# A change to a kernel

A Trainium2 kernel in raw Bass. Each change is traced through the code before it is run; then its result is given, and at the end why.

## The inputs

From the reference program:

~~~python
D_MODEL = 1024
BATCH = 1
SEQ = 2048
DEPTH = 1
DEC_BATCH = 8
DEC_SEQ = 8
PAST_LEN = 16384
PAGE_SIZE = 128
MIX_W = D_MODEL
N_HEADS_ATT = 8
N_KV_HEADS = 2
HEAD_DIM_ATT = 64
GQA_GROUP = N_HEADS_ATT // N_KV_HEADS
ATT_W = N_HEADS_ATT * HEAD_DIM_ATT
WINDOW = 128
ATT_BLOCK = WINDOW
NUM_BUCKETS = 32
MAX_DISTANCE = 128
N_HEADS_MLSTM = 4
DV_MLSTM = (MIX_W - ATT_W) // N_HEADS_MLSTM
DK_MLSTM = DV_MLSTM // 2
MLSTM_W = N_HEADS_MLSTM * DV_MLSTM
MLSTM_CHUNK = 64
D_FF = 4 * D_MODEL
EPS = 1e-6
SPLIT_SIZES = (ATT_W, N_KV_HEADS * HEAD_DIM_ATT, N_KV_HEADS * HEAD_DIM_ATT,
               N_HEADS_MLSTM * DK_MLSTM, N_HEADS_MLSTM * DK_MLSTM, MLSTM_W, MLSTM_W,
               2 * N_HEADS_MLSTM)
IN_COLS = sum(SPLIT_SIZES)
kernel_name = 'hymba_swa_sink_mlstm_decode_step'
_drawn_inputs = setup_inputs
def setup_inputs(seed: int = 0) -> dict:
    key = jax.random.key(seed)
    ks = jax.random.split(key, 24)
    f32 = jnp.float32
    nrm = lambda k, shape, scale: scale * jax.random.normal(k, shape, f32)
    win_cache = min(WINDOW, PAST_LEN)
    return {
        'x_prompt': nrm(ks[0], (BATCH, SEQ, D_MODEL), 1.0),
        'x_sample': nrm(ks[1], (DEC_BATCH, DEC_SEQ, D_MODEL), 1.0),
        'cache_k_win': nrm(ks[2], (DEPTH, DEC_BATCH, win_cache, N_KV_HEADS, HEAD_DIM_ATT), 1.0),
        'cache_v_win': nrm(ks[3], (DEPTH, DEC_BATCH, win_cache, N_KV_HEADS, HEAD_DIM_ATT), 1.0),
        'state_C': nrm(ks[4], (DEPTH, DEC_BATCH, N_HEADS_MLSTM, DK_MLSTM, DV_MLSTM), 0.3),
        'state_n': nrm(ks[5], (DEPTH, DEC_BATCH, N_HEADS_MLSTM, DK_MLSTM), 0.3),
        'state_m': 1.0 + nrm(ks[6], (DEPTH, DEC_BATCH, N_HEADS_MLSTM), 0.5),
        'rel_bias': nrm(ks[7], (NUM_BUCKETS, N_HEADS_ATT), 0.5),
        'norm_mix': 1.0 + nrm(ks[8], (DEPTH, D_MODEL), 0.02),
        'w_in': nrm(ks[9], (DEPTH, D_MODEL, IN_COLS), D_MODEL ** -0.5),
        'b_gates': jnp.concatenate([nrm(ks[10], (DEPTH, N_HEADS_MLSTM), 0.1),
                                    3.0 + nrm(ks[11], (DEPTH, N_HEADS_MLSTM), 0.1)], axis=-1),
        'attn_sinks': nrm(ks[12], (DEPTH, N_HEADS_ATT), 0.5),
        'norm_attn_out': 1.0 + nrm(ks[13], (DEPTH, ATT_W), 0.02),
        'norm_mlstm_out': 1.0 + nrm(ks[14], (DEPTH, MLSTM_W), 0.02),
        'w_out': nrm(ks[15], (DEPTH, MIX_W, D_MODEL), MIX_W ** -0.5),
        'norm_mlp': 1.0 + nrm(ks[16], (DEPTH, D_MODEL), 0.02),
        'w_up': nrm(ks[17], (DEPTH, D_MODEL, D_FF), D_MODEL ** -0.5),
        'w_down': nrm(ks[18], (DEPTH, D_FF, D_MODEL), D_FF ** -0.5),
        'norm_final': 1.0 + nrm(ks[19], (D_MODEL,), 0.02),
    }
def setup_inputs(seed=0):
    import zlib
    import numpy as np
    out = dict(_drawn_inputs(seed))
    spreads = {}
    factors = {'attn_sinks': 8.0,
     'norm_attn_out': 5.334,
     'norm_mlstm_out': 5.588,
     'norm_mlp': 3.784,
     'norm_final': 2.839}
    for name, (base, spread) in spreads.items():
        noise = np.random.default_rng([zlib.crc32(name.encode()), seed]).standard_normal(out[name].shape)
        drawn = base * np.exp(spread * noise) if base else spread * noise
        out[name] = __import__('jax').numpy.asarray(drawn.astype(out[name].dtype))
    for name, factor in factors.items():
        out[name] = (out[name] * factor).astype(out[name].dtype)
    return out
~~~

## The kernel

This version passes the check below. Parts that the changes do not touch are left out, as marked.

~~~python
import math
from contextlib import ExitStack
import concourse.bass as bass
from concourse import mybir
F32 = mybir.dt.float32
F32R = mybir.dt.float32r
ALU = mybir.AluOpType
ACT = mybir.ActivationFunctionType
AX_X = mybir.AxisListType.X
P = 128
D = 1024
KT = D // P
SEQ = 2048
DECB, DECT = 8, 8
NS = DECB * DECT
H, KVH, DH = 8, 2, 64
GQ = H // KVH
WIN = 128
HM, DK, DV = 4, 64, 128
FF = 4 * D
NBUCKET = 32
EPS = 1e-6
LEAST = -3e38
MASKED = -1e30
# ... lines 25 to 28 left out
BLK = TQ // P
# ... lines 30 to 65 left out
    def __init__(self, sem, per, first=0, extra=0):
        self.sem, self.per, self.first, self.extra = sem, per, first, extra
        self.n = 0
    def at(self, q, n):
        v = q * self.per + n + self.first + (self.extra if q > QI else 0)
        assert not isinstance(v, int) or v > 0
        return v
# ... lines 73 to 94 left out
def hymba_layer(nc, x_prompt, x_sample, cache_k_win, cache_v_win, state_C, state_n, state_m, rel_bias,
# ... lines 96 to 100 left out
    with ctx:
        def sb(name, shape, dt=F32, where=ctx):
            return where.enter_context(nc.sbuf_tensor(name, shape, dt))
        raw = [sb(f"w_raw{s}", [P, WMAX // 2]) for s in range(RAW)]
        w_hi = [sb(f"w_hi{b}", [P, WMAX], F32R) for b in range(UNIT_BUFS)]
        w_lo = [sb(f"w_lo{b}", [P, WMAX], F32R) for b in range(UNIT_BUFS)]
# ... lines 107 to 114 stand in the diff
        g_final = sb("g_final", [P, D])
        nsink = sb("nsink", [P, H])
        sink = sb("sink", [P, H])
        bgate = sb("bgate", [P, 2 * HM])
        kk = sb("kk", [P, 2, P + TMAX])
        vv = sb("vv", [P, BLK + 2, KVH, DH + 1])
        Cst = sb("Cst", [P, 2, 2, DV + 1])
        mp = sb("mp", [HM, BLK + 1])
# ... lines 123 to 131 stand in the diff
        knew = sb("knew", [NS, KVH * DH])
        ms = sb("ms", [HM, 2, DECB])
        sinkc = sb("sinkc", [P, 4])
        nsinkc = sb("nsinkc", [P, 4])
        phase = ExitStack()
        zT = sb("zT", [P, 8, TMAX], where=phase)
        vm = sb("vm", [P, BLK, HM, DV + 1], where=phase)
        om = sb("om", [P, BLK, HM * DV], where=phase)
        DT = sb("DT", [P, HM, P], where=phase)
        ST = sb("ST", [P, HM, P], where=phase)
        ib = sb("ib", [P, 2, P], where=phase)
        qI = sb("qI", [P, 2, P], where=phase)
        kw = sb("kw", [P, HM, DK], where=phase)
        hm = sb("hm", [P, HM, DV], where=phase)
        og = sb("og", [P, HM, DV], where=phase)
        Mrow, grow, brow, Mrel = (t[0:HM, :, :] for t in (DT, ST, hm, og))
        both = sb("both", [P, 2, 4 * P], where=phase)
        ogain, osq = both[:, 0, :], both[:, 1, :]
        osum = sb("osum", [P, NS], where=phase)
        vms = sb("vms", [NS, HM, DV + 1], where=phase)
        oms = sb("oms", [NS, HM, DV], where=phase)
        phase.close()
        phase = ExitStack()
        u_hi = [sb(f"u_hi{b}", [P, 4, TMAX], F32R, phase) for b in range(2)]
        u_lo = [sb(f"u_lo{b}", [P, 4, TMAX], F32R, phase) for b in range(2)]
        relu = sb("relu", [P, 2, TMAX], where=phase)
# ... lines 158 to 164 stand in the diff
        ones_col = vv[:, :, :, DH]
        s_pt = flat(PT)[:, 0:1024].rearrange("p (n k) -> p n k", n=4)
        kwm = flat(PT)[:, 1024:2048].rearrange("p (b c) -> p b c", b=4)
# ... lines 168 to 182 left out
        zs = slice(TQ, TMAX)
        ps = [ctx.enter_context(nc.psum_tensor(f"ps{b}", [P, 512], F32)) for b in range(8)]
        bias_line = nc.dram_tensor("bias_line", [H, 3 * P], F32, kind="Internal").ap()
        bias_dram = nc.dram_tensor("bias_rows", [H, P, 3 * P], F32, kind="Internal").ap()
        def signal(name, per, first=0, extra=0):
            return Signal(ctx.enter_context(nc.semaphore(name)), per, first, extra)
# ... lines 189 to 231 left out
        m_out, m_add, ib_ok, d_ok = signal("m_out", BLK), signal("m_add", BLK), signal("ib_ok", BLK), signal("d_ok", BLK)
        s_out, s_ok = signal("s_out", BLK), signal("s_ok", BLK)
        k_out, kw_ok = signal("k_out", BLK), signal("kw_ok", BLK)
# ... lines 235 to 241 stand in the diff
         s_p_ok, s_ptout, s_ptv, s_pta, s_o, s_os, s_on, s_osq, s_osum, s_oss, s_kwm, s_c, s_cok, s_new, s_res, s_nst, s_gread,
         s_mix_vec, s_mix_act, s_split, s_nin, s_nout, s_ncopy) = (
            signal("s_" + n, 0) for n in (
                "in bias0 ck msk cs rows rowsok rrows cols ccols kout kok sout nmax sum "
# ... lines 246 to 271 left out
        def _(sp):
            sp.dma_start(square[:, :, :], c_square).then_inc(first_in.sem, 16)
# ... lines 274 to 353 left out
        def ahead(j):
            return P, j % 2, slice(j * P, (j + 1) * P)
        def ahead_stats(b, k):
            return st[:, 224 + 4 * k + 2 * b:226 + 4 * k + 2 * b]
        def sx_stat(k):
            return st[0:NS, 148 + k:149 + k]
        def sink_share(j):
# ... lines 361 to 366 stand in the diff
        def _(pool):
            pool.wait_ge(bias_vec.sem, bias_vec.at(0, 1))
            pool.dma_start(bias_line, bias_by_distance).then_inc(bias_moved.sem, 16)
            pool.wait_ge(bias_moved.sem, bias_moved.at(0, 16))
            pool.dma_start(bias_dram, bias_line.unsqueeze(1).broadcast_to([H, P, 3 * P])).then_inc(bias_moved.sem, 16)
# ... lines 372 to 381 left out
                        src = bass.AP(attn_sinks.tensor, n // 2 * GQ, [[1, GQ], [0, DECT], [1, 1]])
                        pool.dma_start(sinkc[b4 * 32:(b4 + 1) * 32, n:n + 1], src).then_inc(s_in.sem, 16)
            def lines(q):
# ... lines 385 to 392 stand in the diff
            pool.wait_ge(h_sq.sem, h_sq.at(QI, BLK))
            pool.memset(s_bias, MASKED).then_inc(s_bias0.sem, 1)
            with nc.allow_non_contiguous_dma("n, and short rows of the bias"):
                for h in range(H):
                    g, par = h // GQ, h % 2
                    pool.dma_start(qs[g * DH:(g + 1) * DH, :, h % GQ, :], zT[par * DH:(par + 1) * DH, h // 2, zs].rearrange("p (b t) -> p b t", b=DECB)).then_inc(s_in.sem, 16)
                pool.wait_ge(s_bias0.sem, s_bias0.at(0, 1))
                W3 = 3 * P
                for g in range(KVH):
                    for half in range(2):
                        for b4 in range(4):
                            rs = slice(b4 * 32, (b4 + 1) * 32)
                            at = g * GQ * P * W3 + P - 1
                            src = bass.AP(bias_dram.tensor, at, [[P * W3, GQ], [W3 - 1, DECT], [1, P]])
                            pool.dma_start(s_bias[rs, 2 * g + half, 0:P], src).then_inc(s_in.sem, 16)
                            src = bass.AP(bias_dram.tensor, at + P, [[P * W3, GQ], [W3 - 1, DECT], [1, DECT]])
                            c = P + (half * 4 + b4) * DECT
                            pool.dma_start(s_bias[rs, 2 * g + half, c:c + DECT], src).then_inc(s_in.sem, 16)
# ... lines 411 to 417 left out
                for par in range(2):
                    rs = slice(par * DK, (par + 1) * DK)
                    pool.dma_start(Cs[rs, :, 0:DV], state_C[0].rearrange("b h d e -> (b h) d e").rearrange("(n g) d e -> g d n e", g=2)[par]).then_inc(s_cs.sem, 16)
# ... lines 421 to 424 left out
                pool.dma_start(vwin_sample[0, :, WIN - DECT:WIN], vv[0:NS, BLK + 1, :, 0:DH]).then_inc(fin_out.sem, 16)
                pool.wait_ge(s_os.sem, s_os.at(0, 1))
                for g in range(KVH):
                    pool.dma_start(osn[(1 - g) * DH:(2 - g) * DH, 2 * g:2 * g + 2, :], osg[g * DH:(g + 1) * DH, 1 - g:GQ:2, :]).then_inc(s_on.sem, 16)
# ... lines 429 to 431 left out
                for par in range(2):
                    rs = slice(par * DK, (par + 1) * DK)
                    pool.dma_start(C_sample[0].rearrange("b h d e -> (b h) d e").rearrange("(n g) d e -> g d n e", g=2)[par], Cs[rs, :, 0:DV]).then_inc(s_res.sem, 16)
# ... lines 435 to 445 left out
            pool.dma_start(kwin_prompt[0, 0].rearrange("t g d -> t (g d)"), kwin[:, :]).then_inc(fin_out.sem, 16)
            pool.dma_start(vwin_prompt[0, 0], vv[:, BLK, :, 0:DH]).then_inc(fin_out.sem, 16)
# ... lines 448 to 451 left out
        def _(eng):
# ... lines 453 to 493 left out
            def square_tile(q, last, n):
                NT = BLK + 1 if last else BLK
                R = NS if n == BLK else P
# ... lines 497 to 501 left out
            def high_tile(q, n):
                R = NS if n == BLK else P
# ... lines 504 to 515 left out
            def final_square(q, n):
                NT = BLK + 1
                R = NS if n == BLK else P
# ... lines 519 to 523 left out
            def store_y(q, j, src):
                R = NS if j == BLK else P
# ... lines 526 to 555 left out
            def high_ahead(q, b):
                for j in (2 * b, 2 * b + 1):
                    R, _, cs = ahead(j)
                    for m in range(2):
                        eng.wait_ge(nx_gained.sem, nx_gained.at(q, 2 * j + m + 1))
                        eng.activation(a_hi[:, 4 * m:4 * m + 4, cs], tmp_tile(m)[:, 0:4 * R].rearrange("p (k t) -> p k t", k=4), ACT.Copy).then_inc(nx_high.sem, 1)
# ... lines 562 to 571 left out
            def quarter(q, last):
# ... lines 573 to 584 left out
                for u in range(U_T):
# ... lines 586 to 601 left out
                    if 4 in FM_TILES[u]:
                        for g in range(2):
                            eng.wait_ge(fm_read.sem, fm_read.at(q, 5 * NNI))
                            eng.dma_start(kk[g * DH:(g + 1) * DH, 1, P:P + TQ], kk[(1 - g) * DH:(2 - g) * DH, 0, P:P + TQ]).then_inc(swapped.sem, 16)
# ... lines 606 to 624 left out
                for j in range(BLK):
                    cs = slice(j * P, (j + 1) * P)
                    for h in range(H):
                        if h % GQ == 0:
                            eng.wait_ge(negmax.sem, negmax.at(q, 2 * j + h // GQ + 1))
                        own = wide[:, h, :] if q or j else wide[:, h, P:2 * P]
                        exp(own, own, bias=st[:, 64 + h:65 + h]).then_inc(exp_ok.sem, 1)
# ... lines 632 to 652 left out
                for j in range(BLK):
                    cs = slice(j * P, (j + 1) * P)
                    high_part(q, j + 1, a_hi[:, 0:4, cs], zT[:, 0:4, cs])
                o, plan = 0, o_plan(last)
                for j in range(BLK):
                    eng.wait_ge(m_out.sem, m_out.at(q, j + 1))
                    if j:
                        eng.wait_ge(qi_ok.sem, qi_ok.at(q, j))
                    if j > 1:
# ... lines 662 to 668 stand in the diff
                    if j == 0:
                        guess_rsqrt(q, 1, st[:, 96:96 + BLK], st[:, 104:104 + BLK])
                    eng.wait_ge(m_add.sem, m_add.at(q, j + 1))
                    eng.wait_ge(c_cols.sem, c_cols.at(q, 3))
                    for h in range(HM):
                        ins = exp(DT[:, h, :], DT[:, h, :], bias=cols[:, 1, j, h:h + 1])
# ... lines 675 to 773 left out
            def sample_act(step):
# ... lines 775 to 779 left out
                elif step == "columns":
                    eng.wait_ge(s_cols.sem, s_cols.at(0, 1))
# ... lines 782 to 786 left out
                    for par in range(2):
                        rs = slice(par * DK, (par + 1) * DK)
# ... lines 789 to 841 left out
        def _(eng):
# ... lines 843 to 849 left out
            def tt(out, a, b, op):
                return eng.tensor_tensor(out, a, b, op)
            def refine(q, n, v, y, out, tmp, ready=None):
# ... lines 853 to 862 left out
                eng.tensor_scalar(tmp, tmp, -0.5, 1.5, ALU.mult, ALU.add).then_inc(vec.sem, 1)
# ... lines 864 to 869 left out
            def scale_tile(q, n, sq, root):
                R = NS if n == BLK else P
                v, y, tmp, out = (st[0:R, c + n:c + n + 1] for c in (8, 16, 140, 132))
                eng.wait_ge(ssq.sem, ssq.at(q, sq))
                eng.tensor_scalar(v, st[0:R, n:n + 1], 1.0 / D, EPS, ALU.mult, ALU.add).then_inc(vec.sem, 1)
# ... lines 875 to 882 left out
                eng.scalar_tensor_tensor(out, tmp, 1.5, y, ALU.add, ALU.mult).then_inc(vec.sem, 1)
                eng.wait_ge(vec.sem, vec.next(q))
            def norm_tile(q, last, n):
                R = NS if n == BLK else P
# ... lines 887 to 890 left out
            def low_tile(q, n):
                R = NS if n == BLK else P
# ... lines 893 to 896 left out
            def final_norm(q):
                eng.wait_ge(ssq.sem, ssq.at(q, 2 * BLK))
                eng.tensor_scalar(st[:, 8:8 + BLK], st[:, 0:BLK], 1.0 / D, EPS, ALU.mult, ALU.add).then_inc(var.sem, 1)
# ... lines 900 to 903 left out
            def final_tile(q, n):
                R = NS if n == BLK else P
# ... lines 906 to 916 left out
            def gates(q, R, tiles, absd):
                nt = tiles.stop - tiles.start
                tt(gz[0:R, tiles, :], gz[0:R, tiles, :], bgate[0:R, :].unsqueeze(1).broadcast_to([R, nt, 2 * HM]), ALU.add).then_inc(vec.sem, 1)
# ... lines 920 to 940 left out
            def stabilise(q, n, w, before, buffers, rel, out, ready):
# ... lines 942 to 950 left out
                tt(out(64), grow, Mrow[:, :, w - 1:w].broadcast_to([HM, n, w]), ALU.subtract).then_inc(ready.sem, 1)
# ... lines 952 to 959 left out
            def stabilise(q, n, w, before, buffers, rel, out, ready):
# ... lines 961 to 969 left out
                tt(out(64), grow, Mrow[:, :, w - 1:w].broadcast_to([HM, n, w]), ALU.subtract).then_inc(ready.sem, 1)
# ... lines 971 to 973 left out
            def running_max(q):
# ... lines 975 to 977 left out
                for j in range(BLK):
                    eng.scalar_tensor_tensor(mp[:, j + 1:j + 2], Mrow[:, j, P - 1:P], mp[:, j:j + 1], brow[:, j, P - 1:P], ALU.max, ALU.add).then_inc(vec.sem, 1)
# ... lines 980 to 982 left out
            def sample_vec(step):
# ... lines 984 to 992 left out
                if step == "maximum":
# ... lines 994 to 1001 left out
                    tt(ms[:, 1, :], buffers[0][:, :, w - 1], buffers[2][:, :, w - 1], ALU.add).then_inc(s_rrows.sem, 1)
# ... lines 1003 to 1008 left out
                elif step == "scores":
                    eng.wait_ge(s_sout.sem, s_sout.at(0, 1))
                    for m in range(4):
                        at = m % 2 * 256
                        eng.tensor_tensor_reduce(s_p[:, m, :], ps[2 + m // 2][:, at:at + 192], s_bias[:, m, :], 1.0, LEAST, ALU.add, ALU.max, st[:, 124 + m:125 + m]).then_inc(vec.sem, 1)
# ... lines 1014 to 1017 left out
                    tt(st[:, 80:84], st[:, 64:68], sinkc[:, :], ALU.add).then_inc(s_esa.sem, 1)
                    eng.wait_ge(s_ib.sem, s_ib.at(0, 1))
                    tt(DT[0:NS, :, 0:NS], ps[4][0:NS, 0:HM * NS].rearrange("p (h t) -> p h t", h=HM), smask[:, 0, :].unsqueeze(1).broadcast_to([NS, HM, NS]), ALU.add).then_inc(s_dadd.sem, 1)
# ... lines 1021 to 1028 left out
                    tt(kw[0:NS, :, :], ps[6][0:NS, 128:384].rearrange("p (h d) -> p h d", h=HM), cols[0:NS, 2, 0, :].unsqueeze(2).broadcast_to([NS, HM, DK]), ALU.mult).then_inc(s_kw.sem, 1)
# ... lines 1030 to 1032 left out
                    for par in range(2):
                        own = lambda t: t[0:NS, :, 0:NS].rearrange("p (i r) t -> p r i t", r=2)[:, par]
# ... lines 1035 to 1038 left out
                    tt(st[:, 88:92], st[:, 72:76], st[:, 80:84], ALU.add).then_inc(vec.sem, 1)
# ... lines 1040 to 1052 left out
                elif step == "heads":
# ... lines 1054 to 1065 left out
                    tt(og[0:NS, :, :], oms[:, :, :], st[0:NS, 112:116].unsqueeze(2).broadcast_to([NS, HM, DV]), ALU.mult).then_inc(vec.sem, 1)
# ... lines 1067 to 1073 left out
                    for g in range(KVH):
                        rs = slice(g * DH, (g + 1) * DH)
# ... lines 1076 to 1085 left out
                elif step == "mix":
                    eng.wait_ge(s_hsq.sem, s_hsq.at(0, 1))
                    eng.tensor_reduce(st[0:NS, 100:104], og[0:NS, :, :], AX_X, ALU.add).then_inc(vec.sem, 1)
                    eng.wait_ge(vec.sem, vec.next(q))
                    eng.tensor_scalar(st[0:NS, 104:108], st[0:NS, 100:104], 1.0 / DV, EPS, ALU.mult, ALU.add).then_inc(s_mix_vec.sem, 1)
                    eng.wait_ge(s_osq.sem, s_osq.at(0, 1))
                    eng.tensor_reduce(osum[:, 0:NS], osq[:, 0:4 * NS].rearrange("p (i t) -> p t i", i=4), AX_X, ALU.add).then_inc(s_osum.sem, 1)
                    tt(og_att, osn, gains[:, 1, 0:4].unsqueeze(2).broadcast_to([P, 4, NS]), ALU.mult).then_inc(s_mix_vec.sem, 1)
                elif step == "scales":
# ... lines 1095 to 1097 left out
                    eng.tensor_scalar(st[0:NS, 96:97], ps[7][0:NS, 0:1], 1.0 / (H * DH), EPS, ALU.mult, ALU.add).then_inc(s_mix_vec.sem, 1)
                    eng.wait_ge(s_mix_vec.sem, s_mix_vec.at(0, 1))
                    refine(q, 1, st[0:NS, 104:108], st[0:NS, 108:112], st[0:NS, 108:112], st[0:NS, 140:144], s_mix_act)
                    tt(hm[0:NS, :, :], hm[0:NS, :, :], st[0:NS, 108:112].unsqueeze(2).broadcast_to([NS, HM, DV]), ALU.mult).then_inc(s_hn.sem, 1)
# ... lines 1102 to 1105 left out
                elif step == "last":
                    eng.wait_ge(s_hout.sem, s_hout.at(0, 1))
                    tt(og_mem, ps[6][:, 0:4 * NS].rearrange("p (k t) -> p k t", k=4), gains[:, 1, 4:8].unsqueeze(2).broadcast_to([P, 4, NS]), ALU.mult).then_inc(s_mix_vec.sem, 1)
                    eng.wait_ge(s_mix_act.sem, s_mix_act.at(0, 4))
                    tt(a_lo[:, 4:8, zs], og_mem, a_hi[:, 4:8, zs].bitcast(F32), ALU.subtract).then_inc(s_split.sem, 1)
            def scale_ahead(q, b):
                eng.wait_ge(nx_ssq.sem, nx_ssq.at(q, 2 * b + 2))
                eng.tensor_scalar(ahead_stats(b, 1), ahead_stats(b, 0), 1.0 / D, EPS, ALU.mult, ALU.add).then_inc(nx_var.sem, 1)
# ... lines 1114 to 1121 left out
                eng.scalar_tensor_tensor(y, tmp, 1.5, y, ALU.add, ALU.mult).then_inc(nx_vec.sem, 1)
# ... lines 1123 to 1129 left out
            def take_ahead(q, b):
                def low(n):
                    j, m = divmod(n, 2)
                    _, _, cs = ahead(j)
                    eng.wait_ge(nx_high.sem, nx_high.at(q, n + 1))
                    tt(a_lo[:, 4 * m:4 * m + 4, cs], tmp_tile(m).rearrange("p (k t) -> p k t", k=4), a_hi[:, 4 * m:4 * m + 4, cs].bitcast(F32), ALU.subtract).then_inc(nx_split.sem, 1)
# ... lines 1136 to 1144 left out
            def sample_scale():
                eng.wait_ge(sx_act.sem, sx_act.at(0, SX_SSQ))
                eng.tensor_scalar(sx_stat(1), sx_stat(0), 1.0 / D, EPS, ALU.mult, ALU.add).then_inc(sx_vec.sem, 1)
# ... lines 1148 to 1155 left out
                eng.scalar_tensor_tensor(y, tmp, 1.5, y, ALU.add, ALU.mult).then_inc(sx_vec.sem, 1)
# ... lines 1157 to 1170 left out
            def score_max(q, j):
                if j:
                    eng.wait_ge(pt_out.sem, pt_out.at(q, 4 * j))
                for h in range(H):
# ... lines 1175 to 1178 left out
                    if q or j:
                        eng.tensor_tensor_reduce(wide[:, h, :], ps[b][:, at:at + 2 * P], bias[:, h, :], 1.0, LEAST, ALU.add, ALU.max, mx).then_inc(sc_read.sem, 1)
                    else:
                        eng.tensor_tensor_reduce(wide[:, h, P:2 * P], ps[b][:, at + P:at + 2 * P], bias[:, h, P:2 * P], 1.0, LEAST, ALU.add, ALU.max, mx).then_inc(sc_read.sem, 1)
# ... lines 1183 to 1188 left out
                tt(sink_share(j), st[:, 64:72], sink[:, :], ALU.add).then_inc(es_arg.sem, 1)
            def divide(q, j):
# ... lines 1191 to 1193 left out
                for g in range(KVH):
                    eng.wait_ge(o_out.sem, o_out.at(q, 2 * j + g + 1))
                    tt(den[:, g, :], values_at(g)[:, :, DH], es[:, g, :], ALU.add).then_inc(den_ok.sem, 1)
# ... lines 1197 to 1202 left out
                on = ogain[:, :].rearrange("p (g h d) -> p g h d", g=KVH, h=GQ)
                for g in range(KVH):
                    ins = tt(on[:, g], values_at(g)[:, :, 0:DH], den[:, g, :].unsqueeze(2).broadcast_to([P, GQ, DH]), ALU.mult)
# ... lines 1206 to 1212 left out
            def take_values(q, j):
                eng.wait_ge(on_out.sem, on_out.at(q, j + 1))
                tt(zT[:, 0:4, j * P:(j + 1) * P], ps[7][:, :].rearrange("p (i t) -> p i t", i=4), gains[:, 1, 0:4].unsqueeze(2).broadcast_to([P, 4, P]), ALU.mult).then_inc(gained.sem, 1)
# ... lines 1216 to 1222 stand in the diff
            def weigh(q, j):
                eng.wait_ge(s_out.sem, s_out.at(q, j + 1))
                eng.wait_ge(d_ok.sem, d_ok.at(q, j + 1))
                for par in range(2):
                    own = lambda t: t[:, :, :].rearrange("p (i r) t -> p r i t", r=2)[:, par]
                    ins = tt(own(ST), ps[5 + 2 * par][:, 0:2 * P].rearrange("p (i t) -> p i t", i=2), own(DT), ALU.mult)
                ins.then_inc(s_ok.sem, 1)
                eng.wait_ge(s_ok.sem, s_ok.at(q, j + 1))
            def heads(q, j):
# ... lines 1232 to 1245 left out
                tt(og[:, :, :], om4, st[:, 112:116].unsqueeze(2).broadcast_to([P, HM, DV]), ALU.mult).then_inc(vec.sem, 1)
# ... lines 1247 to 1250 left out
            def update_state(q, j):
                eng.wait_ge(c_out.sem, c_out.at(q, j + 1))
                for i in range(2):
                    at = 116 + 2 * (j % 2) + i
                    for par in range(2):
                        rs = slice(par * DK, (par + 1) * DK)
# ... lines 1257 to 1262 left out
            def gain_heads(q, NT, j):
# ... lines 1264 to 1266 left out
                tt(og4, ps[2 + j % 2][:, :].rearrange("p (i t) -> p i t", i=4), gains[:, 1, 4:8].unsqueeze(2).broadcast_to([P, 4, P]), ALU.mult).then_inc(gained.sem, 1)
            def low_heads(q, NT, j):
                cs = slice(j * P, (j + 1) * P)
                eng.wait_ge(gained.sem, gained.at(q, BLK + j + 1))
                low_part(q, BLK + j + 1, a_lo[:, 4:8, cs], ogain[:, :].rearrange("p (k t) -> p k t", k=4), a_hi[:, 4:8, cs])
            def quarter(q, last):
# ... lines 1273 to 1306 left out
                def op_step(o):
# ... lines 1308 to 1317 left out
                    if i < 2:
                        eng.scalar_tensor_tensor(xs, src, st[0:R, 24 + j:25 + j], xs, ALU.mult, ALU.add).then_inc(op_read.sem, 1)
                    else:
                        if o == 2 * NT:
                            eng.wait_ge(op_read.sem, op_read.at(q, o))
                        tt(xs, src, xs, ALU.add).then_inc(op_read.sem, 1)
# ... lines 1324 to 1380 left out
                eng.tensor_scalar(st[:, 96:96 + BLK], st[:, 100:100 + BLK], 1.0 / (H * DH), EPS, ALU.mult, ALU.add).then_inc(var.sem, 1)
                eng.wait_ge(gained.sem, gained.at(q, BLK))
                for j in range(BLK):
                    cs = slice(j * P, (j + 1) * P)
# ... lines 1385 to 1390 left out
                for j in range(BLK):
# ... lines 1392 to 1397 left out
                    tt(kw[:, :, :], ps[6][:, 0:HM * DK].rearrange("p (h d) -> p h d", h=HM), cols[:, 2, j, :].unsqueeze(2).broadcast_to([P, HM, DK]), ALU.mult).then_inc(kw_ok.sem, 1)
                    if j == BLK - 1:
                        eng.wait_ge(h_sq.sem, h_sq.at(q, BLK - 1))
                        eng.tensor_scalar(st[:, 176:188], st[:, 160:172], 1.0 / DV, EPS, ALU.mult, ALU.add).then_inc(var.sem, 1)
# ... lines 1402 to 1423 left out
                eng.tensor_scalar(st[:, 188:192], st[:, 172:176], 1.0 / DV, EPS, ALU.mult, ALU.add).then_inc(var.sem, 1)
# ... lines 1425 to 1427 left out
                if last:
# ... lines 1429 to 1438 left out
                    eng.tensor_copy(kwin[:, :], ps[6][:, 0:P]).then_inc(kwin_vec.sem, 1)
# ... lines 1440 to 1479 left out
                def step(kind, c, half, u, i):
# ... lines 1481 to 1509 left out
                    else:
                        eng.wait_ge(dn_read.sem, dn_read.at(q, 2 * NT * c))
                        for n, (j, R) in enumerate(tiles):
# ... lines 1513 to 1515 left out
                            tt(xs, xs, ps[4 + n % 4][0:R, :], ALU.add).then_inc(dn_read.sem, 1)
# ... lines 1517 to 1528 left out
            for t, v in ((mp, 0.0), (Cst, 0.0), (kk, 0.0), (vv, 0.0), (rows, 0.0), (st, 1.0), (gz, 0.0)):
                eng.memset(t[(slice(None),) * len(t.shape)], v).then_inc(setup.sem, 1)
# ... lines 1531 to 1534 left out
            eng.memset(bias[NBUCKET:NBUCKET + 1, 4, 0:H], MASKED).then_inc(setup.sem, 1)
# ... lines 1536 to 1553 left out
        def _(eng):
# ... lines 1555 to 1570 left out
            def turn(q, n):
                R = NS if n == BLK else P
# ... lines 1573 to 1597 left out
            def scores(q, j):
                cs = slice(j * P, (j + 1) * P)
                eng.wait_ge(pt_vec.sem, pt_vec.at(q, 2 * j))
                eng.wait_ge(pt_act.sem, pt_act.at(q, 2 * j))
                for h in range(H):
                    g, par = h // GQ, h % 2
                    rs = slice(par * DH, (par + 1) * DH)
# ... lines 1605 to 1608 left out
            def turn_probs(q, j):
                for b in range(4):
                    g, half = b // 2, b % 2
                    eng.wait_ge(exp_ok.sem, exp_ok.at(q, H * j + GQ * (g + 1)))
                    for hh in range(GQ):
                        ins = eng.transpose(ps[turned_at(b)][:, hh * P:(hh + 1) * P], wide[:, GQ * g + hh, half * P:(half + 1) * P], ident[:, :])
                    ins.then_inc(pt_out.sem, 1)
            def values(q, j):
# ... lines 1617 to 1620 left out
                for g in range(KVH):
# ... lines 1622 to 1625 left out
            def turn_values(q, j):
                eng.wait_ge(on_ok.sem, on_ok.at(q, j + 1))
                for i in range(4):
                    ins = eng.transpose(ps[7][:, i * P:(i + 1) * P], ogain[:, i * P:(i + 1) * P], ident[:, :])
                ins.then_inc(on_out.sem, 1)
            def relate(q, NT, j):
                cs = slice(j * P, (j + 1) * P)
                if j:
                    eng.wait_ge(m_add.sem, m_add.at(q, j))
# ... lines 1635 to 1648 stand in the diff
                else:
                    eng.wait_ge(on_ok.sem, on_ok.at(q, BLK))
                for i in range(2):
                    ins = eng.transpose(ps[6][:, i * P:(i + 1) * P], zT[:, 6 + i, j * P:(j + 1) * P], ident[:, :])
# ... lines 1653 to 1666 left out
            def state_sums(q, j):
                eng.wait_ge(kw_ok.sem, kw_ok.at(q, j + 1))
                for h in range(HM):
                    i, par = h // 2, h % 2
                    ins = eng.matmul(ps[6][par * DK:(par + 1) * DK, i * (DV + 1):(i + 1) * (DV + 1)], kw[:, h, :], vm[:, j, h, :], start=True, stop=True)
                ins.then_inc(c_out.sem, 1)
            def turn_heads(q, NT, j):
# ... lines 1674 to 1677 left out
                for h in range(HM):
                    ins = eng.transpose(ps[2 + j % 2][:, h * P:(h + 1) * P], om[:, j, h * DV:(h + 1) * DV], ident[:, :])
                ins.then_inc(h_out.sem, 1)
            def sample_pe(o):
                if o == 0:
                    eng.wait_ge(dn_read.sem, dn_read.at(QM, 0))
                    eng.wait_ge(s_msk.sem, s_msk.at(0, 16 * 2))
                    eng.transpose(ps[6][:, 0:2 * DECB], n_in, ident[0:2 * DECB, 0:2 * DECB]).then_inc(s_nin.sem, 1)
                    out = ps[4][0:HM, 0:NS]
                    eng.matmul(out, gz[0:NS, BLK, 0:HM], ident[0:NS, 0:NS], start=True, stop=False)
                    eng.matmul(out, lf[0:NS, BLK, :], smask[:, 2, :], start=False, stop=True)
                    eng.matmul(ps[5][0:HM, 0:NS], lf[0:NS, BLK, :], smask[:, 1, :], start=True, stop=True).then_inc(s_rows.sem, 1)
                    eng.wait_ge(s_ck.sem, s_ck.at(0, 16))
                    for b in range(DECB):
                        ins = eng.transpose(ps[2 + b // 4][:, (b % 4) * P:(b % 4 + 1) * P], ck[:, b, :], ident[:, :])
# ... lines 1693 to 1699 stand in the diff
                    eng.wait_ge(s_kok.sem, s_kok.at(0, 1))
                    eng.wait_ge(s_in.sem, s_in.at(0, S_IN))
                    for half in range(2):
                        for g in range(KVH):
                            rs = slice(g * DH, (g + 1) * DH)
                            bank, at = ps[2 + g], half * 256
                            for b4 in range(4):
                                b = half * 4 + b4
                                eng.matmul(bank[b4 * 32:(b4 + 1) * 32, at:at + P], qs[rs, b, :, :].rearrange("p h t -> p (h t)"), ckT[rs, b, :], start=True, stop=True)
                                ins = eng.matmul(bank[b4 * 32:(b4 + 1) * 32, at + P:at + P + NS], qs[rs, b, :, :].rearrange("p h t -> p (h t)"), kk[rs, 0, P + TQ:P + TMAX], start=True, stop=True)
                    ins.then_inc(s_sout.sem, 1)
                    for h in range(HM):
                        i, par = h // 2, h % 2
                        rs = slice(par * DK, (par + 1) * DK)
                        ins = eng.matmul(ps[5 + 2 * par][0:NS, i * NS:(i + 1) * NS], zT[rs, 6 + i, zs], zT[rs, 4 + i, zs], start=True, stop=True)
                    ins.then_inc(s_tout.sem, 1)
                elif o == 2:
                    eng.wait_ge(s_ccols.sem, s_ccols.at(0, 3))
                    for i in range(2):
                        eng.transpose(ps[6][0:NS, P + i * P:P + (i + 1) * P], zT[:, 6 + i, zs], ident[:, :])
                    eng.transpose(ps[6][0:NS, 3 * P:4 * P], kk[:, 0, P + TQ:P + TMAX], ident[:, :]).then_inc(s_k2.sem, 1)
                elif o in (3, 4):
# ... lines 1722 to 1733 left out
                    for par in range(2):
                        rs = slice(par * DK, (par + 1) * DK)
# ... lines 1736 to 1746 left out
                    else:
                        eng.wait_ge(s_ptv.sem, s_ptv.at(0, 1))
                        eng.wait_ge(s_pta.sem, s_pta.at(0, 1))
                        for g in range(KVH):
                            rs = slice(g * DH, (g + 1) * DH)
# ... lines 1752 to 1770 left out
                elif o == 7:
                    eng.wait_ge(s_cok.sem, s_cok.at(0, DECB))
                    eng.transpose(ps[6][0:2 * DECB, 0:P], Cs[:, :, DV], ident[:, :]).then_inc(s_nout.sem, 1)
                    eng.wait_ge(s_osum.sem, s_osum.at(0, 1))
                    eng.wait_ge(s_h.sem, s_h.at(0, 1))
                    eng.matmul(ps[7][0:NS, 0:1], osum[:, 0:NS], ones[:, 0:1], start=True, stop=True).then_inc(s_oss.sem, 1)
# ... lines 1777 to 1782 left out
            def quarter(q, last):
# ... lines 1784 to 1846 left out
                for j in range(BLK):
# ... lines 1848 to 1850 left out
                    if j == 0:
                        eng.wait_ge(lf_ok.sem, lf_ok.at(q, 1))
                        for i in range(BLK):
                            eng.transpose(ps[6][0:HM, i * P:(i + 1) * P], gz[:, i, 0:HM], ident[:, :])
                            ins = eng.matmul(ps[7][0:HM, i * P:(i + 1) * P], lf[:, i, :], triu[:, :], start=True, stop=True)
# ... lines 1856 to 1865 left out
                        eng.wait_ge(g_read.sem, g_read.at(q, 1))
                    values(q, j)
                    if j == BLK - 1:
                        tm_step(o + 2)
# ... lines 1870 to 1876 stand in the diff
                turn_values(q, BLK - 1)
                eng.wait_ge(c_cols.sem, c_cols.at(q, 3))
                eng.wait_ge(tm_read.sem, tm_read.at(q, 4 * NTI))
                relate(q, NT, 0)
# ... lines 1881 to 1895 left out
                if last:
# ... lines 1897 to 1902 left out
                    eng.transpose(ps[6][:, 0:P], kk[:, 0, TQ:TQ + P], ident[:, :]).then_inc(kwin_ps.sem, 1)
# ... lines 1904 to 1988 left out
_OUTS = [(1, SEQ, D), (DECB, DECT, D), (1, 1, WIN, KVH, DH), (1, 1, WIN, KVH, DH), (1, 1, HM, DK, DV),
         (1, 1, HM, DK), (1, 1, HM), (1, DECB, WIN, KVH, DH), (1, DECB, WIN, KVH, DH),
         (1, DECB, HM, DK, DV), (1, DECB, HM, DK), (1, DECB, HM)]
# ... lines 1992 to 2003 stand in the diff
        d = 2 * P - 1 - n
        if not 0 <= d <= WIN:
            row = NBUCKET
        elif d < exact:
            row = d
        else:
            row = min(exact + int(math.log(d / exact) / math.log(128 / exact) * (NBUCKET - exact)), NBUCKET - 1)
        bucket[row, n] = 1.0
    s = np.arange(NS)
    same = s[:, None] // DECT == s[None, :] // DECT
    causal = same & (s[:, None] <= s[None, :])
    sample = np.zeros((NS, 200), np.float32)
    sample[:, 0:64] = np.where(causal, 0.0, MASKED)
    sample[:, 64:128] = causal
    sample[:, 128:192] = -sample[:, 64:128]
    sample[:, 192:200] = s[:, None] // DECT == np.arange(DECB)[None, :]
    return {"c_square": square, "c_bucket": bucket, "c_sample": sample}
# ... lines 2021 to 2036 left out
~~~

## The check

Each version is built for the chip and then run in the instruction-level simulator with its race detector on. The run must end, and the outputs must be finite and agree with the reference within bounds. A version can fail by a data race, a semaphore race, a deadlock, NaN or inf, wrong values, a read of memory that it has not written, or a refusal by the build. The simulator fills memory that was never written with NaN and refuses most reads of bytes that still belong to an earlier tile. The race detector takes semaphore waits and drains, with what follows from them, as order. Queue order serves between TensorE's matmuls and transposes, except in the row-tile case below; on another engine it does not order a compute instruction's write after an earlier compute instruction's read, whatever the distance. It also counts as data races, when nothing orders them, two engines on one PSUM bank and 32-partition quadrant, reads included; two matmuls from different row tiles of one tiling mode into one bank and quadrant; and two Pool instructions in which different Q7 cores both read or both write the same 16 partitions, the cores being counted from each operand's start partition. A wait on an engine's compute instruction covers its earlier compute instructions. Most reads of SBUF or PSUM bytes last written under another tensor's name are refused, padding included.

## Change 1, to the kernel above

~~~diff
--- before.py
+++ after.py
@@ -107,8 +107,8 @@
         a_hi = sb("a_hi", [P, KT, TMAX], F32R)
         a_lo = sb("a_lo", [P, KT, TMAX], F32R)
         x1 = sb("x1", [P, BLK + 1, D])
-        square = sb("square", [P, 5, P])
-        ident, triu, ntriu, cmask, ones = (square[:, i, :] for i in range(5))
+        square = sb("square", [P, 4, P])
+        ident, triu, cmask, ones = (square[:, i, :] for i in range(4))
         bias = sb("bias", [P, H, 2 * P])
         g_mlp = sb("g_mlp", [P, D])
         gains = sb("gains", [P, 2, KT])
@@ -123,9 +123,9 @@
         wide = sb("wide", [P, H, 2 * P])
         PT = sb("PT", [P, 4, 4 * P])
         st = sb("st", [P, 240])
-        rows = sb("rows", [96, BLK, P])
-        kwin = sb("kwin", [P, KVH * DH])
-        Mline = sb("Mline", [3 * 32 + 1, HM * P])
+        rows = sb("rows", [P, BLK, P])
+        kwin = rows[:, 0, :]
+        Mline = sb("Mline", [DK + 1, BLK, 2, P])
         gz = sb("gz", [P, BLK + 1, 2 * HM])
         lf = sb("lf", [P, BLK + 1, HM])
         cols = sb("cols", [P, 3, BLK, HM])
@@ -158,7 +158,7 @@
         usq = sb("usq", [P, 2, TMAX], where=phase)
         phase.close()
         eps_col = st[:, 146:147]
-        srow = Mline[0:HM, 0:5 * NS].rearrange("p (i t) -> p i t", i=5)
+        srow = Mline[0:HM, :, :, :].rearrange("p j i t -> p (j i t)")[:, 0:5 * NS].rearrange("p (i t) -> p i t", i=5)
         def flat(t):
             return t[(slice(None),) * len(t.shape)].rearrange("p a b c -> p (a b c)" if len(t.shape) == 4 else "p a b -> p (a b)")
         s_p = flat(wide)[:, 0:768].rearrange("p (n k) -> p n k", n=4)
@@ -235,7 +235,7 @@
         qi_ok, n_out = signal("qi_ok", BLK), signal("n_out", BLK)
         c_out, c_ok = signal("c_out", BLK), signal("c_ok", BLK, 1)
         h_ok, h_sq, hn_ok, h_out = signal("h_ok", BLK), signal("h_sq", BLK), signal("hn_ok", BLK), signal("h_out", BLK)
-        m_line = signal("m_line", 16 * BLK)
+        m_line = signal("m_line", 16 * HM)
         carried = signal("carried", 2, 1)
         (s_in, s_bias0, s_ck, s_msk, s_cs, s_rows, s_rowsok, s_rrows, s_cols, s_ccols, s_kout, s_kok, s_sout, s_nmax, s_sum,
          s_esa, s_esok, s_mout, s_ib, s_dadd, s_d, s_tout, s_k2, s_st, s_q, s_kw, s_h, s_hsq, s_hn, s_hout,
@@ -361,6 +361,8 @@
             return st[:, 72 + 8 * (j % 2):80 + 8 * (j % 2)]
         def values_at(g):
             return ps[7 - g][:, 0:GQ * (DH + 1)].rearrange("p (h e) -> p h e", h=GQ)
+        def max_at(par):
+            return ps[5 + 2 * par][:, 2 * P:4 * P]
         def tmp_tile(n):
             return PT[:, n % 2, :]
         @block.gpsimd
@@ -385,8 +387,9 @@
                 pool.wait_ge(r_rows.sem, r_rows.at(q, 1))
                 if q:
                     pool.wait_ge(m_out.sem, m_out.at(q, 0))
-                for j in range(BLK):
-                    pool.dma_start(Mline[32 * j:32 * j + 1, :].rearrange("p (h t) -> p h t", h=HM), Mrel[:, j, :]).then_inc(m_line.sem, 16)
+                for h in range(HM):
+                    i, par = h // 2, h % 2
+                    pool.dma_start(Mline[par * DK:par * DK + 1, :, i, :], Mrel[h:h + 1, :, :]).then_inc(m_line.sem, 16)
             for q in range(QM):
                 lines(q)
             pool.wait_ge(split.sem, split.at(QI, 2 * BLK))
@@ -662,7 +665,7 @@
                         eng.wait_ge(c_ok.sem, c_ok.at(q, j - 1))
                     for par in range(2):
                         rs = slice(par * DK, (par + 1) * DK)
-                        src = ps[4][rs, :].rearrange("p (i g t) -> p g i t", g=2, i=2)[:, par]
+                        src = max_at(par)[rs, :].rearrange("p (i t) -> p i t", i=2)
                         exp(ib[rs, :, :], src)
                         ins = exp(st[rs, 116 + 2 * (j % 2):118 + 2 * (j % 2)], src[:, :, P - 1])
                     ins.then_inc(ib_ok.sem, 1)
@@ -1216,7 +1219,10 @@
             def relate(q, j):
                 eng.wait_ge(m_out.sem, m_out.at(q, j + 1))
                 eng.wait_ge(ib_ok.sem, ib_ok.at(q, j + 1))
-                tt(DT[:, :, :], ps[4][:, :].rearrange("p (h t) -> p h t", h=HM), cmask.unsqueeze(1).broadcast_to([P, HM, P]), ALU.add).then_inc(m_add.sem, 1)
+                for par in range(2):
+                    own = DT[:, :, :].rearrange("p (i r) t -> p r i t", r=2)[:, par]
+                    ins = tt(own, max_at(par).rearrange("p (i t) -> p i t", i=2), cmask.unsqueeze(1).broadcast_to([P, 2, P]), ALU.add)
+                ins.then_inc(m_add.sem, 1)
                 if j:
                     eng.wait_ge(n_out.sem, n_out.at(q, j))
                 tt(qI[:, :, :], zT[:, 4:6, j * P:(j + 1) * P], ib[:, :, :], ALU.mult).then_inc(qi_ok.sem, 1)
@@ -1635,14 +1641,16 @@
                     eng.wait_ge(s_ok.sem, s_ok.at(q, j))
                 else:
                     eng.wait_ge(gained.sem, gained.at(q, BLK))
-                    eng.wait_ge(m_line.sem, m_line.at(q, 16 * BLK))
-                row = slice(32 * j, 32 * j + 1)
-                eng.matmul(ps[4][:, :], ones[row, :], Mline[row, :], start=True, stop=True).then_inc(m_out.sem, 1)
+                    eng.wait_ge(m_line.sem, m_line.at(q, 16 * HM))
                 for h in range(HM):
                     i, par = h // 2, h % 2
                     rs = slice(par * DK, (par + 1) * DK)
                     ins = eng.matmul(ps[5 + 2 * par][:, i * P:(i + 1) * P], zT[rs, 6 + i, cs], zT[rs, 4 + i, cs], start=True, stop=True)
                 ins.then_inc(s_out.sem, 1)
+                for par in range(2):
+                    row = slice(par * DK, par * DK + 1)
+                    ins = eng.matmul(max_at(par), ones[row, :], Mline[row, j, :, :].rearrange("p i t -> p (i t)"), start=True, stop=True)
+                ins.then_inc(m_out.sem, 1)
             def turn_keys(q, j):
                 if j:
                     eng.wait_ge(c_ok.sem, c_ok.at(q, j))
@@ -1693,7 +1701,7 @@
                     ins.then_inc(s_kout.sem, 1)
                 elif o == 1:
                     eng.wait_ge(s_rowsok.sem, s_rowsok.at(0, 1))
-                    eng.transpose(ps[6][0:NS, 0:96], rows[:, 0, 0:NS], ident[0:96, 0:96]).then_inc(s_cols.sem, 1)
+                    eng.transpose(ps[6][0:NS, 0:96], rows[0:96, 0, 0:NS], ident[0:96, 0:96]).then_inc(s_cols.sem, 1)
                     for h in range(HM):
                         ins = eng.matmul(ps[4][:, h * NS:(h + 1) * NS], ident[0:HM, h:h + 1].broadcast_to([HM, P]), srow[:, 4, :], start=True, stop=True)
                     ins.then_inc(s_mout.sem, 1)
@@ -1870,7 +1878,7 @@
                     o += 3
                 eng.wait_ge(r_rows.sem, r_rows.at(q, 1))
                 for i in range(BLK):
-                    ins = eng.transpose(ps[0][:, i * 96:(i + 1) * 96], rows[:, i, :], ident[0:96, 0:96])
+                    ins = eng.transpose(ps[0][:, i * 96:(i + 1) * 96], rows[0:96, i, :], ident[0:96, 0:96])
                 ins.then_inc(g_cols.sem, 1)
                 for o in range(o, 4 * NTI):
                     tm_step(o)
@@ -1992,12 +2000,11 @@
 def constants():
     import numpy as np
     i = np.arange(P)
-    square = np.zeros((P, 5, P), np.float32)
+    square = np.zeros((P, 4, P), np.float32)
     square[:, 0] = i[:, None] == i[None, :]
     square[:, 1] = i[:, None] <= i[None, :]
-    square[:, 2] = -square[:, 1]
-    square[:, 3] = np.where(i[:, None] <= i[None, :], 0.0, MASKED)
-    square[:, 4] = 1.0
+    square[:, 2] = np.where(i[:, None] <= i[None, :], 0.0, MASKED)
+    square[:, 3] = 1.0
     bucket = np.zeros((NBUCKET + 1, 3 * P), np.float32)
     exact = NBUCKET // 2
     for n in range(3 * P):
~~~

### Trace

1. Hunks in order.
 - `square` goes from 5 to 4 planes; `ntriu` goes, `cmask` becomes plane 2 and `ones` plane 3.
 - `rows` becomes `[P, BLK, P]`, `kwin` becomes `rows[:, 0, :]`, and `Mline` becomes `[DK + 1, BLK, 2, P]`.
 - `srow` is a flattened view of the new `Mline`.
 - `m_line` counts 16*HM per quarter.
 - `max_at(par)` is columns 256:512 of banks 5 and 7.
 - Pool fills `Mline` with one DMA per head.
 - ScalarE's `exp` and VectorE's `relate` read `max_at`.
 - TensorE's `relate` issues the scores first, then two K=1 matmuls.
 - Two transposes take `rows[0:96, ...]`.
 - `constants()` builds four planes.

2. Planes. `square[:, 2]` is now the 0/MASKED mask and `square[:, 3]` is 1.0, matching `cmask, ones` at 2 and 3. `ident` and `triu` keep 0 and 1. Does anything still read `ntriu`? The printed gate sums use `triu[:, :]`, and the sample's negative sums use `smask[:, 2, :]`. No printed line names `ntriu`. The declaration of `c_square` is left out.

3. Layout of `Mline`. The stat slices `st[:, 160:172]` and `st[:, 172:176]` cover 4*BLK values, so BLK=4. For h=0: i=0, par=0, destination `Mline[0:1, :, 0, :]`, shape [1,4,128]; source `Mrel[0:1, :, :]`, shape [1,4,128]. h=1 goes to partition 64, i=0; h=2 to partition 0, i=1; h=3 to partition 64, i=1. Both partitions are then full, 4*2*128 values each, and 65 partitions include index 64. Partition steps are in dim 0 only and the last dim is contiguous. The matmul for j reads `Mline[row, j, :, :]`, 256 values, all written.

4. Meaning. `max_at(par)` column i*128+t holds `Mrel[2i+par, j, t]`. The old bank 4 held head h at h*128+t, read through `(i g t)` with g = par, hence the same head 2i+par. ScalarE's `src` is [64,2,128] for `ib[rs, :, :]`, and `src[:, :, P - 1]` is [64,2] for two `st` columns. In VectorE's `relate`, `own` selects DT heads par and par+2, with `max_at(par)` as [128,2,128] and `cmask` broadcast to the same shape. After both trips all four heads are written. One input is PSUM and one SBUF, which the Trainium skill's PSUM page permits (at most one PSUM tensor input).

5. Counts. Four DMAs of 16 make 64 per quarter, and `m_line.at(q, 16 * HM)` is 64, 128, 192 and so on. The old 16*BLK was also 64. Could a later quarter's DMAs fill an earlier wait? Pool first waits `m_out.at(q, 0)`, all earlier `m_out` increments. TensorE makes those only after its earlier `m_line` wait, and completed matmuls mean the old rows were read. That closes both the semaphore question and the overwrite of `Mline`. `m_out`, `s_out` and `m_add` still increment once per j.

6. Is there a cycle in the new issue order? At j=0 TensorE waits for `gained` and `m_line`, then issues scores and maxima without a wait between them. ScalarE waits `m_out`, gives `ib_ok`; VectorE waits both, gives `m_add`; ScalarE gives `d_ok`; `weigh` gives `s_ok`. At j=1 TensorE waits for `m_add` 1 and `s_ok` 1. At j=3 the counts are 3 and 3. No printed consumer must act between scores and maxima.

7. Bank 5 and 7 collisions. ScalarE now reads the banks that hold the scores. Can TensorE still be writing scores? The scores precede the maxima, and a wait on `m_out` covers earlier instructions. Can VectorE read at the same time? Its `relate` waits `ib_ok.at(q, j + 1)`, on the last `exp` from PSUM, and `weigh` comes later. Can the next trip's TensorE write meet a reader? `m_add` closes `max_at` and `s_ok` closes the `weigh` reads. For the first trip, bank 7's values reader ends at `gained.at(q, BLK)`, and `tm_read.at(q, 4 * NTI)` precedes `relate(q, NT, 0)`. The output matmuls of lines 1653 to 1666 are left out. Any of them in banks 5 or 7 already shared those banks with the scores, but whether columns 256:512 hold something there is not printed.

8. Accumulation bits. The maximum matmul uses start=True in the scores' bank. The PSUM page says this clears bits over the bank, not data. The scores are finished with start=True, stop=True and nothing accumulates on them, so they stay intact. The second score, i=1, likewise only clears bits.

9. Row tiles. In bank 5 the scores use partitions 0:64 and the maximum partition 0. In bank 7 they use 64:128 and 64. Neither bank gets two different row tiles of one mode from these lines: par=0 goes only to 5 and par=1 only to 7. Start partitions 0 and 64 are legal, and `ones[row, :]` with `Mline[row]` share their start. The outputs span 128 partitions and 256 columns, inside one bank. The closing line is `max_at(par), ones[row, :]`.

10. `srow`. It flattens four partitions to 1024 columns and takes 320. It now overlaps j=0 and the first 64 columns of j=1 on partition 0. Could the sample's write meet a late read by an earlier quarter's maximum matmul? VectorE itself waited `m_out.at(q, j + 1)` for every j in `relate`. Against a later refill, partition 0 columns 0:320 were already overwritten by the old j=0 DMA, so the overlap of `srow` with refills is the same footprint; partition 64 is outside `srow`. The placing of the last quarter's `lines` call is left out.

11. `kwin` inside `rows`. Who reads `rows[:, 0, :]` when the copy lands? The column transposes do, ending at `g_cols`, and the sample's transpose ending at `s_cols`. `kwin` is filled under `if last`, from a TensorE transpose `.then_inc(kwin_ps.sem, 1)` issued after the `rows` transposes of that quarter. VectorE's wait on it stands in left-out lines, but the source in bank 6 requires it, and it covers earlier TensorE reads. Could sample rows overwrite `kwin` before the pool's DMA? The sample starts on `dn_read.at(QM, 0)`, the end of the quarters before QM, and its pool work is issued before the `kwin_prompt` DMA. That puts the sample before the `last` tail. No printed writer of `rows` follows it. `kwin[:, :]` is [128,128], fitting both copy and DMA.

12. `rows` height. The setup memset covers all of its 128 partitions. Both printed transposes restrict to `rows[0:96, ...]`, matching `ident[0:96, 0:96]` and the 96-column outputs.

13. Space. `Mline` grows from 2048 to 4096 bytes per partition. `kwin` returns 512 and a `square` plane 512. `rows` keeps 2048, since only its height grew. The net is +1024 bytes. WMAX, RAW and the buffer counts are left out, so the total cannot be formed.

14. Weighing. The head mapping, the counts and the bank order all close. The riskiest new access is ScalarE's read of banks 5 and 7, closed by `m_out` after the scores, by VectorE's `ib_ok` wait and by TensorE's `m_add` and `s_ok` waits. The remaining risks are the 1 KiB of growth, hidden uses of `ntriu` or of columns 256:512, and the lifetime of `kwin`. None is shown to fail, so the forecast is a pass.

Verdict before the run: it passes the check (chance of passing: 80 in 100).

### Result

The version passed the check.

## Why change 1 passed

A near version failed with a data race:

~~~text
PsumBankConflict: PSUM bank conflict (core 0): PE WRITE(ps4) and the earlier PE WRITE(ps4) both use PSUM bank 4, partitions 0-31, and nothing orders them: the earlier instruction is PE instruction #830 and engine PE is only synchronized with PE instructions through #829. PSUM collision: two Tensor Engine matmuls from different row tiles (stationary operands at SBUF partitions 0 and 32, tiling mode 32x128) write the same PSUM bank quadrant (partitions 0-127 and 0-127) without ordering. The PE array runs different row tiles of one tiling mode concurrently; on trn2 this is NRT error 1004 (PSUM_COLLISION) at 4 or more fp32 columns per matmul and silently wrong sums at 1-2 columns.
[cut]
~~~

From that version to this one (the hunks that bear on the fault; 5 others are left out):

~~~diff
--- before.py
+++ after.py
@@ -124,7 +124,7 @@
         PT = sb("PT", [P, 4, 4 * P])
         st = sb("st", [P, 240])
-        rows = sb("rows", [96, BLK, P])
-        kwin = sb("kwin", [P, KVH * DH])
-        Mline = sb("Mline", [3 * 32 + 1, BLK * P])
+        rows = sb("rows", [P, BLK, P])
+        kwin = rows[:, 0, :]
+        Mline = sb("Mline", [DK + 1, BLK, 2, P])
         gz = sb("gz", [P, BLK + 1, 2 * HM])
         lf = sb("lf", [P, BLK + 1, HM])
@@ -362,4 +362,6 @@
         def values_at(g):
             return ps[7 - g][:, 0:GQ * (DH + 1)].rearrange("p (h e) -> p h e", h=GQ)
+        def max_at(par):
+            return ps[5 + 2 * par][:, 2 * P:4 * P]
         def tmp_tile(n):
             return PT[:, n % 2, :]
@@ -387,5 +389,6 @@
                     pool.wait_ge(m_out.sem, m_out.at(q, 0))
                 for h in range(HM):
-                    pool.dma_start(Mline[32 * h:32 * h + 1, :].rearrange("p (j t) -> p j t", j=BLK), Mrel[h:h + 1, :, :]).then_inc(m_line.sem, 16)
+                    i, par = h // 2, h % 2
+                    pool.dma_start(Mline[par * DK:par * DK + 1, :, i, :], Mrel[h:h + 1, :, :]).then_inc(m_line.sem, 16)
             for q in range(QM):
                 lines(q)
@@ -663,5 +666,5 @@
                     for par in range(2):
                         rs = slice(par * DK, (par + 1) * DK)
-                        src = ps[4][rs, :].rearrange("p (i g t) -> p g i t", g=2, i=2)[:, par]
+                        src = max_at(par)[rs, :].rearrange("p (i t) -> p i t", i=2)
                         exp(ib[rs, :, :], src)
                         ins = exp(st[rs, 116 + 2 * (j % 2):118 + 2 * (j % 2)], src[:, :, P - 1])
@@ -1217,5 +1220,8 @@
                 eng.wait_ge(m_out.sem, m_out.at(q, j + 1))
                 eng.wait_ge(ib_ok.sem, ib_ok.at(q, j + 1))
-                tt(DT[:, :, :], ps[4][:, :].rearrange("p (h t) -> p h t", h=HM), cmask.unsqueeze(1).broadcast_to([P, HM, P]), ALU.add).then_inc(m_add.sem, 1)
+                for par in range(2):
+                    own = DT[:, :, :].rearrange("p (i r) t -> p r i t", r=2)[:, par]
+                    ins = tt(own, max_at(par).rearrange("p (i t) -> p i t", i=2), cmask.unsqueeze(1).broadcast_to([P, 2, P]), ALU.add)
+                ins.then_inc(m_add.sem, 1)
                 if j:
                     eng.wait_ge(n_out.sem, n_out.at(q, j))
@@ -1638,12 +1644,12 @@
                     eng.wait_ge(m_line.sem, m_line.at(q, 16 * HM))
                 for h in range(HM):
-                    row = slice(32 * h, 32 * h + 1)
-                    ins = eng.matmul(ps[4][:, h * P:(h + 1) * P], ones[row, :], Mline[row, cs], start=True, stop=True)
-                ins.then_inc(m_out.sem, 1)
-                for h in range(HM):
                     i, par = h // 2, h % 2
                     rs = slice(par * DK, (par + 1) * DK)
                     ins = eng.matmul(ps[5 + 2 * par][:, i * P:(i + 1) * P], zT[rs, 6 + i, cs], zT[rs, 4 + i, cs], start=True, stop=True)
                 ins.then_inc(s_out.sem, 1)
+                for par in range(2):
+                    row = slice(par * DK, par * DK + 1)
+                    ins = eng.matmul(max_at(par), ones[row, :], Mline[row, j, :, :].rearrange("p i t -> p (i t)"), start=True, stop=True)
+                ins.then_inc(m_out.sem, 1)
             def turn_keys(q, j):
                 if j:
~~~

The change could most easily break where TensorE issues K=1 matmuls from different row tiles with no wait between them.

In the near version, `row = slice(32 * h, 32 * h + 1)` feeds `ps[4][:, h * P:(h + 1) * P]` for h = 0 to 3. The stationary operands start at partitions 0, 32, 64 and 96, and all four outputs go to bank 4, all 128 partitions. The message names ps4, stationary partitions 0 and 32 and mode 32x128. Disjoint columns do not help.

Here the two rows lie at partitions 0 and 64, and `max_at(par)` is `ps[5 + 2 * par][:, 2 * P:4 * P]`. Partition 0 therefore writes only bank 5 and partition 64 only bank 7. Each of these banks also gets its scores from `zT[rs, ...]` starting at the same partition.

The rule stands in the message and on the Trainium skill's PSUM page: different row tiles of one mode may not write one bank and quadrant unordered.

The kernel before the change issued one such matmul per j. At j > 0 it first passed `m_add.at(q, j)`, which follows VectorE's read of the previous output.

On a chip. No chip run of this version is shown, and a pass in the simulator leaves that open.

The trace in hindsight. Step 9 decided it: "par=0 goes only to 5 and par=1 only to 7" is the property the near version lacks. Step 7 closes the new readers of banks 5 and 7 through `m_out`, `ib_ok`, `m_add` and `s_ok`. Recounted: `m_line` 4 * 16 = 64, `Mline` 2048 to 4096 bytes per partition, net growth 1024 bytes.

Steps 2, 7, 10, 11 and 13 rest partly on left-out lines; step 11 infers the wait on `kwin_ps` and the order of sample and tail. The pass settles, for the build and simulator, the space, any leftover `ntriu`, columns 256:512 of banks 5 and 7, and the life of `kwin` in `rows`. Step 14 names ScalarE's read as the riskiest access, although the row tiles are where the near version failed.

To carry over. When a change splits a broadcast into several small-K matmuls issued without waits, list each one's start partition and output bank, and check that no bank and quadrant receives two row tiles of one tiling mode, even at disjoint columns.
